# Two transformer blocks with mixed attention branches and product-key expert layers

A Trainium2 kernel in raw Bass, and a series of changes to it. Each change is traced through the code, then its result is given.

Weights stream through `ring`, four slots of 1024 values per partition; the Scalar engine (the Vector engine for the `DVE_SPLITS` steps) makes the high part `whi`, the GPSIMD or Vector engine the low part `wlo`, and `split_product` sums three matmuls per product. In `experts`, 32 u rounds of four tiles fill banks 0 and 1, and the Scalar engine applies the activation into `act`. The Vector engine builds one-hot operands with `hot`, the tensor engine turns them into gates in banks 6 and 7, and `apply` multiplies `act` in place, 32 token groups for each half of the rows. `left` and `rest_of` then split `act` into `shi` and `slo`, and 32 v rounds accumulate in banks 0 to 3. Semaphore counts order the engines: `slot_used`, `hi_ready` and `lo_ready` for weights, `gates_ready`, `gates_used`, `shi_ready` and `pair_ready` for gated rows.

## The inputs

The reference program's inputs, by name, type and shape:

~~~text
x: float32 [1, 256, 1024]
norm_attn: float32 [1, 1024]
w_in: float32 [1, 1024, 6656]
ret_q_norm: float32 [1, 64]
ret_k_norm: float32 [1, 64]
ret_group_norm: float32 [1, 1024]
sb_q_norm: float32 [1, 64]
sb_k_norm: float32 [1, 64]
w_branch_ret: float32 [1, 1024, 1024]
w_branch_sb: float32 [1, 512, 1024]
w_out: float32 [1, 1024, 1024]
norm_ffn: float32 [1, 1024]
peer_w_q: float32 [1, 1024, 2048]
peer_sub_keys_1: float32 [1, 128, 128]
peer_sub_keys_2: float32 [1, 128, 128]
peer_u: float32 [1, 16384, 1024]
peer_v: float32 [1, 16384, 1024]
norm1_g_2: float32 [1, 1024]
w_in_2: float32 [1, 1024, 3584]
rec_lb_logits_2: float32 [2, 512]
rec_norm_g_2: float32 [1, 512]
w_out_2: float32 [1, 1024, 1024]
norm2_g_2: float32 [1, 1024]
peer_wq_2: float32 [1, 1024, 2048]
peer_subkeys_2: float32 [1, 8, 2, 128, 128]
peer_u_2: float32 [1, 16384, 1024]
peer_v_2: float32 [1, 16384, 1024]
normf_g_2: float32 [1024]
~~~

## The kernel

This version passes the check below. Parts that the changes do not touch are left out, as marked.

~~~python
from contextlib import ExitStack
import numpy as np
import concourse.bass as bass
from concourse import mybir
P = 128
F32 = mybir.dt.float32
F16 = mybir.dt.float16
F32R = mybir.dt.float32r
U32 = mybir.dt.uint32
ALU = mybir.AluOpType
ACT = mybir.ActivationFunctionType
AX = mybir.AxisListType
D = 1024
S = 256
TT = S // P
KC = D // P
EPS = 1e-6
HEADS = 8
HD = 64
RDV = 128
REC_H = 4
TOPK = 16
NKEY = 128
SLOT = 1024
SC = 256
KH = SLOT // SC
HALVES = KC // KH
RING = 4
IN1 = [("rq", 0, 512), ("rk", 512, 512), ("rv", 1024, 1024), ("sq", 3072, 512), ("sk", 3584, 512),
       ("sv", 4096, 512), ("rg", 2048, 1024), ("ga", 4608, 1024), ("gb", 5632, 1024)]
IN2 = [("fr", 2048, 512), ("qr", 1536, 512), ("qa", 0, 512), ("ka", 512, 512), ("va", 1024, 512),
       ("ir", 2560, 512), ("gr", 3072, 512)]
def slots_of(groups):
    return [(n, o) for n, _, w in groups for o in range(0, w, SC)]
IN1_SLOTS, IN2_SLOTS = slots_of(IN1), slots_of(IN2)
N_EXP = NKEY * NKEY
E_TILES = N_EXP // P
ROUNDS = E_TILES // RING
Q_TILES = 2 * HEADS
HALF = NKEY // 2
HALF_ROUND = ROUNDS // 2
U_MID = 12
TOK = 8
GROUPS = S // TOK
GATE_SCALE = 2.0 ** 14
assert GROUPS == 2 * HALF_ROUND
POOL_PLACES, DVE_PLACES = (0, 2), (1, 3)
ORDER = [("in1", HALVES * len(IN1_SLOTS)), ("ret", HALVES * 4), ("sb", 4), ("out1", HALVES * 4), ("q1", Q_TILES),
         ("u1", E_TILES), ("v1", E_TILES), ("in2", HALVES * len(IN2_SLOTS)), ("out2", HALVES * 4), ("q2", Q_TILES),
         ("u2", E_TILES), ("v2", E_TILES)]
FIRST, N_SLOTS = {}, 0
for _name, _n in ORDER:
    FIRST[_name] = N_SLOTS
    N_SLOTS += _n
assert all(FIRST[_k] % RING == 0 for _k in ("q1", "u1", "v1", "in2", "q2", "u2", "v2")) and N_SLOTS % RING == 0
HEADNORM = (1, 3, 9, 11)
DVE_SPLITS = range(15, len(IN1_SLOTS))
def schedule1():
    steps = []
    for s in range(len(IN1_SLOTS)):
        steps.append(("proj", s))
        for i in range(4):
            if s == HEADNORM[i]:
                steps.append(("headnorm", i))
            if s == HEADNORM[i] + (4 if i < 2 else 3):
                steps.append(("headT", i))
        if 8 <= s < 8 + HEADS:
# ... lines 68 to 110 left out
def block_program(nc, weights, const1, const2, gains, keys_in, x, out):
    with ExitStack() as ctx:
        def sb(name, shape, dt=F32):
            return ctx.enter_context(nc.sbuf_tensor(name, shape, dt))
        def over_at(name, base, at, shape, dt=F32):
            return nc.alloc_sbuf_tensor_at(name, shape, dt, offset=offset_of[base] + at)
        def sem(name):
            return ctx.enter_context(nc.semaphore(name))
        offset_of = {}
        def placed(name, shape, dt=F32):
            offset_of[name] = nc.sbuf_base
            return sb(name, shape, dt)
        ring = sb("ring", [P, RING, SLOT])
        whi = sb("whi", [P, RING, SLOT], F32R)
        wlo = sb("wlo", [P, RING, SLOT], F32R)
        act = placed("act", [P, NKEY, S])
        xres = sb("xres", [P, TT, D])
        hT = placed("hT", [P, KC, S])
# ... lines 129 to 137 left out
        ps = ctx.enter_context(nc.psum_tensor("ps", [P, 8, 512], F32))
# ... lines 139 to 157 left out
        def carve(at, *shape):
            n = int(np.prod(shape))
            names = "abcd"[:len(shape)]
            ap = flat[:, at:at + n]
            if len(shape) > 1:
                ap = ap.rearrange(f"p ({' '.join(names)}) -> p {' '.join(names)}",
                                  **{c: k for c, k in zip(names[1:], shape[1:])})
            return ap, at + n
# ... lines 166 to 189 left out
        def col(n, *shape):
            nonlocal cc
            k = int(np.prod((n,) + shape))
            ap = c1[:, cc:cc + k]
            cc += k
            return ap
# ... lines 196 to 240 left out
        def mstat(h, k, t):
            return stat[:, 4, (h % 2) * 6 + 2 * k + t:(h % 2) * 6 + 2 * k + t + 1]
        def mstat2(h, k):
            return stat[:, 4, (h % 2) * 6 + 2 * k:(h % 2) * 6 + 2 * k + 2]
        def level(ap, l):
            h = 1 << (l - 1)
            if len(ap.shape) == 4:
                ap = ap.rearrange("p h t c -> p (h t c)")
            return ap.rearrange("p (n b) -> p n b", b=2 * h), h
# ... lines 250 to 333 left out
        def bank(i, a=0, b=512):
            return ps[:, i, a:b]
        def row(w, at):
            return ps[:, 4 + w // 2, bass.ds((w % 2) * S + at, TOK)]
        LEFT = {n: 4 * i for i, n in enumerate(("in1", "ret", "mix", "q1", "in2", "cat", "q2"))}
        @block.sync
        def _(sp):
            def load(k, j):
                sp.dma_start(ring[:, j, :], weights[k * RING + j]).then_inc(slot_in[j], 16)
# ... lines 343 to 355 left out
        def _(pool):
            def lows(first, end, places):
                with pool.Fori(first, end) as k:
                    for j in places:
                        pool.wait_ge(hi_ready[j], k + 1)
                        pool.tensor_tensor(wlo[:, j, :], ring[:, j, :], whi[:, j, :].bitcast(F32), ALU.subtract)\
                            .then_inc(lo_ready[j], 1)
# ... lines 363 to 371 left out
        N_TURN, N_CONST = 16 * 2, 16 * 4
        def tiles(ap):
            return ap.rearrange("p t (h c) -> p (t h) c", c=HD)
        @block.tensor
        def _(pe):
            def norm_transposes(k):
                pe.wait_ge(nxs, TT * (k + 1))
                for b in range(4):
                    for j in range(2):
                        for t in range(TT):
                            mm = pe.transpose(bank(b, j * S + t * P, j * S + (t + 1) * P),
                                              xs[:, t, (2 * b + j) * P:(2 * b + j + 1) * P], ident[:, :])
                    mm.then_inc(nT, 1)
            def turn16(src, k):
                for b in range(4):
                    for j in range(2):
                        for t in range(TT):
                            mm = pe.transpose(bank(b, j * S + t * P, j * S + (t + 1) * P), src(t, 2 * b + j),
                                              ident[:, :])
                    mm.then_inc(t_ready, 1)
            def split_product(dst, wide, narrow, start, stop):
                pe.matmul(dst, wide[0], narrow[0], start=start, stop=False, skip_group_check=True)
                pe.matmul(dst, wide[0], narrow[1], start=False, stop=False, skip_group_check=True)
                return pe.matmul(dst, wide[1], narrow[0], start=False, stop=stop, skip_group_check=True)
            def natural(lhs, i, u, wait, halves=HALVES, left=None):
                for half in range(halves):
# ... lines 398 to 401 left out
                    for t in range(TT):
                        for c in range(KH):
# ... lines 404 to 406 left out
                            mm = split_product(bank(4 + u % 2, t * SC, (t + 1) * SC),
                                               [l[:, kc, t * P:(t + 1) * P] for l in lhs],
                                               [w[:, j, c * SC:(c + 1) * SC] for w in (whi, wlo)], kc + t == 0,
                                               half == halves - 1 and c == KH - 1)
                    mm.then_inc(slot_used, 1)
            def columns(i, u, wait, left=None):
                for half in range(HALVES):
# ... lines 414 to 417 left out
                    for t in range(2):
                        for c in range(KH):
# ... lines 420 to 422 left out
                            mm = split_product(bank(4 + u % 2, t * S, (t + 1) * S),
                                               [w[:, j, c * SC + t * P:c * SC + (t + 1) * P] for w in (whi, wlo)],
                                               (hhi[:, kc, :], hlo[:, kc, :]), kc + t == 0, half == HALVES - 1 and c == KH - 1)
                    mm.then_inc(slot_used, 1)
            H = (hhi, hlo)
            def rows(h):
                return slice(HD * (h % 2), HD * (h % 2) + HD)
# ... lines 430 to 505 left out
            def attention2():
                base = len(IN1_SLOTS)
                pe.wait_ge(const2_in, 16)
                for what, i in schedule2():
# ... lines 510 to 530 left out
                    elif what == "m_values":
# ... lines 532 to 536 left out
                        w, v = mpT[:, i % 2, :], raw2["va"][:, :, i * HD:(i + 1) * HD]
                        pe.matmul(ps[rows(i), 2, 0:S], v[:, 0, :], w[:, 0:S], start=True, stop=False,
                                  skip_group_check=True)
                        pe.matmul(ps[rows(i), 2, P:S], v[:, 1, :], w[:, S:S + P], start=False, stop=True,
                                  skip_group_check=True).then_inc(m_out, 1)
                    elif what == "rec_level":
                        pe.wait_ge(g_qk, i + 1)
                        kl, ql = ((kk, colT["qr"].rearrange("p h (t c) -> p h t c", t=TT)) if i == 0 else (kL2, qL2) if i % 2
                                  else (kL, qL))
                        if i < 8:
                            for t in range(TT):
# ... lines 548 to 552 left out
                                mm.then_inc(g_s, 1)
                        else:
                            pe.wait_ge(g_sc, TT * 8 - 1)
                            for h in range(REC_H):
# ... lines 557 to 559 left out
                    elif what == "rec_values":
# ... lines 561 to 564 left out
                        for t in range(TT):
                            for h in range(REC_H):
                                mm = pe.matmul(bank(6 + t, h * P, (h + 1) * P), Ssum[:, t, h, :], ir[:, t, h * P:(h + 1) * P],
                                               start=True, stop=(t == 0))
                                if t:
                                    mm = pe.matmul(bank(6 + t, h * P, (h + 1) * P), Sx[:, h, :], ir[:, 0, h * P:(h + 1) * P],
                                                   start=False, stop=True)
                            mm.then_inc(g_y, 1)
                pe.wait_ge(g_out, 1)
# ... lines 574 to 579 left out
                for u in range(4):
                    natural(H, FIRST["out2"] + HALVES * u, 4 + u, o_used, left=LEFT["cat"] if u == 0 else None)
            def experts(b, keys):
                n = peer[b]
                first_q, first_u, first_v = FIRST[f"q{b + 1}"], FIRST[f"u{b + 1}"], FIRST[f"v{b + 1}"]
                def tile(j, dst, left=None):
                    for kc in range(KC):
                        if left is not None and kc % 2 == 0:
                            pe.wait_ge(left_ready, left + kc // 2 + 1)
                        c = slice(kc * P, (kc + 1) * P)
                        mm = split_product(dst, (whi[:, j, c], wlo[:, j, c]), (hhi[:, kc, :], hlo[:, kc, :]),
                                           kc == 0, kc == KC - 1)
                    mm.then_inc(slot_used, 1)
                for h in range(HEADS + 1):
                    if h < HEADS:
                        for c in range(2):
                            pe.wait_ge(lo_ready[(2 * h + c) % RING], (first_q + 2 * h + c) // RING + 1)
                            if h >= 2 and c == 0:
                                pe.wait_ge(n["q_copied"], h - 1)
                            tile((2 * h + c) % RING, bank(4 + h % 2, c * S, (c + 1) * S),
                                 LEFT[f"q{b + 1}"] if h + c == 0 else None)
                    if h:
                        g = h - 1
                        pe.wait_ge(n["q_copied"], g + 1)
                        if g >= 2:
                            pe.wait_ge(n["s_copied"], g - 1)
                        for t in range(TT):
                            for c in range(2):
                                kT = keys[:, c if b == 0 else 2 * g + c, :]
                                mm = pe.matmul(bank(6 + g % 2, (2 * t + c) * P, (2 * t + c + 1) * P),
                                               qT[:, g % 2, c, t * P:(t + 1) * P], kT, start=True, stop=True)
                        mm.then_inc(n["s_ready"], 1)
                def gates(k, base, c):
                    pe.wait_ge(n["hot_ready"], k * 2 + (base + c + 1))
                    if not (isinstance(k, int) and k * 2 + base + c < 2):
                        pe.wait_ge(n["gates_used"], k * 2 + (base + c - 1))
                    for q in range(TOK):
                        for w in range(2):
                            mm = pe.matmul(bank(6 + c, q * HALF, (q + 1) * HALF), hot2[:, c, q, :],
                                           hot1[:, c, w, q, :], start=(q + w == 0), stop=(w == 1), skip_group_check=True)
                    mm.then_inc(n["gates_ready"], 1)
                def u_round(k, first=False, gated=False):
                    for j in range(RING):
                        pe.wait_ge(lo_ready[j], k + (first_u // RING + 1))
                        if j % 2 == 0 and not first:
                            pe.wait_ge(n["gelu_done"], k * 2 + (j // 2 - 1))
                        tile(j, bank(j // 2, (j % 2) * S, (j % 2 + 1) * S))
                        if gated and j % 2:
                            gates(k, -GROUPS, j // 2)
                u_round(0, first=True)
                with pe.Fori(1, U_MID) as k:
                    u_round(k)
                pe.wait_ge(n["sel_ready"], 1)
                pe.wait_ge(n["s_copied"], HEADS)
                for w in range(3):
                    for t in range(TT):
                        mm = pe.transpose(bank(4 + w // 2, (w % 2) * S + t * P, (w % 2) * S + (t + 1) * P),
                                          esel[:, t, w, :, :].rearrange("p h k -> p (h k)"), ident[:, :])
                mm.then_inc(n["selT_ready"], 1)
                with pe.Fori(U_MID, HALF_ROUND) as k:
                    u_round(k)
                u_round(HALF_ROUND, gated=True)
                with pe.Fori(HALF_ROUND + 1, ROUNDS) as k:
                    u_round(k, gated=True)
                pe.wait_ge(n["gelu_done"], E_TILES // 2)
                def v_round(k, first=False, last=False, gated=False):
                    for j in range(RING):
                        pe.wait_ge(lo_ready[j], k + (first_v // RING + 1))
                        if j % 2 == 0:
                            pe.wait_ge(n["pair_ready"], k * 2 + (j // 2 + 1))
                        for t in range(TT):
                            for half in range(2):
                                c, a = slice(half * 512, (half + 1) * 512), slice(t * P, (t + 1) * P)
                                mm = split_product(bank(2 * t + half),
                                                   (shi[:, j // 2, j % 2, a], slo[:, j // 2, j % 2, a]),
                                                   (whi[:, j, c], wlo[:, j, c]), first and j == 0, last and j == RING - 1)
                        mm.then_inc(slot_used, 1)
                        if gated and j % 2:
                            gates(k, GROUPS, j // 2)
                v_round(0, first=True, gated=True)
                with pe.Fori(1, HALF_ROUND) as k:
                    v_round(k, gated=True)
                with pe.Fori(HALF_ROUND, ROUNDS - 1) as k:
                    v_round(k)
                v_round(ROUNDS - 1, last=True)
                pe.wait_ge(slot_used, first_v + E_TILES)
                pe.nop().then_inc(n["acc_ready"], 1)
            pe.wait_ge(turn_in, N_TURN)
            norm_transposes(0)
            pe.wait_ge(const_in, N_CONST)
            attention1()
            norm_transposes(1)
            experts(0, keys1)
            norm_transposes(2)
            attention2()
            norm_transposes(3)
            pe.wait_ge(keys2_in, 16)
            experts(1, keys2)
        @block.scalar
        def _(eng):
            steps = [0]
            def settle(ins):
                steps[0] += 1
                ins.then_inc(act_step, 1)
                eng.wait_ge(act_step, steps[0])
# ... lines 685 to 703 left out
            def highs_to(end):
                for m in range(split[0], end):
                    eng.wait_ge(slot_in[m % RING], 16 * (m // RING + 1))
                    if m >= RING:
                        eng.wait_ge(slot_used, m - RING + 1)
                    eng.activation(whi[:, m % RING, :], ring[:, m % RING, :], ACT.Copy).then_inc(hi_ready[m % RING], 1)
                split[0] = end
            def turned(k):
                for b in range(4):
                    eng.wait_ge(t_ready, 4 * k + b + 1)
                    eng.activation(hT[:, 2 * b:2 * b + 2, :], bank(b).rearrange("p (j c) -> p j c", j=2), ACT.Copy)\
                       .then_inc(t_copied, 1)
            def rows(h):
                return slice(HD * (h % 2), HD * (h % 2) + HD)
            FUNC = {"rg": ACT.Silu, "ga": ACT.Sigmoid, "gb": ACT.Sigmoid, "qr": ACT.Silu, "gr": ACT.Silu,
                    "fr": ACT.Sigmoid}
            def attention1():
                for what, i in schedule1():
                    if what == "proj":
                        name, off = IN1_SLOTS[i]
                        eng.wait_ge(slot_used, HALVES * (i + 1))
                        eng.activation(raw1[name][:, :, off:off + SC], bank(4 + i % 2).rearrange("p (t c) -> p t c", t=TT),
                                       FUNC.get(name, ACT.Copy)).then_inc(proj_copied, 1)
# ... lines 727 to 737 left out
                    elif what == "ret_values":
                        eng.wait_ge(rv_ready, i + 1)
                        eng.activation(rety[:, :, i, :], bank(6, 0, S).rearrange("p (t c) -> p t c", t=TT), ACT.Copy)\
                           .then_inc(rv_copied, 1)
                    elif what == "ret_norm" and i == 2:
                        eng.wait_ge(rg_var, 1)
                        eng.activation(stat[:, 4, :], stat[:, 5, :], ACT.Sqrt).then_inc(rg_std, 1)
# ... lines 745 to 761 left out
            def attention2():
# ... lines 763 to 765 left out
                for what, i in schedule2():
                    if what == "proj":
                        name, off = IN2_SLOTS[i]
                        u = base + i
                        eng.wait_ge(slot_used, FIRST["in2"] + HALVES * (i + 1))
                        dst = (colT[name][:, off // P:off // P + 2, :] if name in colT else raw2[name][:, :, off:off + SC])
                        eng.activation(dst, bank(4 + u % 2).rearrange("p (t c) -> p t c", t=2), FUNC.get(name, ACT.Copy))\
                           .then_inc(proj_copied, 1)
                        highs_to(FIRST["in2"] + HALVES * (i + 1) + RING)
                    elif what == "m_scores":
                        eng.wait_ge(m_max, i + 1)
                        for t in range(TT):
                            c = slice(0, P) if t == 0 else slice(P, P + S)
                            eng.activation(ml[:, i % 2, c], ml[:, i % 2, c], ACT.Exp, bias=mstat(i, 0, t),
                                           accum_out=mstat(i, 1, t)).then_inc(m_exp, 1)
# ... lines 781 to 788 left out
                    elif what == "rec_prep":
                        eng.wait_ge(g_f, 1)
                        eng.activation(dlt.rearrange("p h t c -> p (h t c)"), colT["fr"].rearrange("p h c -> p (h c)"),
                                       ACT.Ln).then_inc(g_log, 1)
                    elif what == "rec_decay" and i:
                        eng.wait_ge(g_dlt, i)
                        if i < 8:
                            v, h = level(dlt, i)
                            eng.activation(v[:, :, h:], v[:, :, h:], ACT.Exp)
                            eng.activation(v[:, :, 0:h], v[:, :, 0:h], ACT.Exp, scale=-1.0).then_inc(g_exp, 1)
                        else:
                            eng.activation(dlt[:, :, 0, :], dlt[:, :, 0, :], ACT.Exp, scale=-1.0)
                            eng.activation(dlt[:, :, 1, :], cum[:, :, 1, :], ACT.Exp).then_inc(g_exp, 1)
                    elif what == "rec_level" and i == 8:
                        eng.wait_ge(g_s, TT * 8 + 1)
                        eng.activation(Sx.rearrange("p h c -> p (h c)"), bank(6), ACT.Copy).then_inc(g_sx, 1)
# ... lines 805 to 817 left out
            def experts(b):
                n = peer[b]
                first_q, first_u, first_v = FIRST[f"q{b + 1}"], FIRST[f"u{b + 1}"], FIRST[f"v{b + 1}"]
                def high(m, j, k=0):
                    eng.wait_ge(slot_in[j], k * 16 + 16 * (m // RING + 1))
                    eng.wait_ge(slot_used, k * RING + (m - RING + 1))
                    eng.activation(whi[:, j, :], ring[:, j, :], ACT.Copy).then_inc(hi_ready[j], 1)
                for h in range(HEADS + 1):
                    if h < HEADS:
                        eng.wait_ge(slot_used, first_q + 2 * h + 2)
                        if h >= 2:
                            eng.wait_ge(n["s_ready"], h - 1)
                        eng.activation(qT[:, h % 2, :, :], bank(4 + h % 2).rearrange("p (c t) -> p c t", c=2), ACT.Copy)\
                           .then_inc(n["q_copied"], 1)
                        for c in range(2):
                            high(first_q + 2 * h + c + RING, (2 * h + c) % RING)
                    if h:
                        eng.wait_ge(n["s_ready"], h)
                        if h > 4:
                            eng.wait_ge(n["scores_used"], h - 4)
                        eng.activation(scores[:, (h - 1) % 4, :, :, :],
                                       bank(6 + (h - 1) % 2).rearrange("p (t c k) -> p t c k", t=TT, c=2), ACT.Copy)\
                           .then_inc(n["s_copied"], 1)
                def u_round(k):
                    for j in range(0, RING, 2):
                        high(first_u + j + RING, j, k)
                        high(first_u + j + 1 + RING, j + 1, k)
                        eng.activation(act[:, bass.ds(k * RING + j, 2), :], bank(j // 2).rearrange("p (e t) -> p e t", e=2),
                                       gelu).then_inc(n["gelu_done"], 1)
                def left(p, j):
                    eng.activation(shi[:, j, :, :], act[:, bass.ds(p * 2, 2), :], ACT.Copy).then_inc(n["shi_ready"], 1)
                gelu = ACT.Gelu_apprx_tanh if b == 0 else ACT.Gelu
                eng.preload_act_table(gelu)
                with eng.Fori(0, U_MID) as k:
                    u_round(k)
                eng.wait_ge(n["sums_ready"], 1)
                eng.activation(esel[:, :, 2, :, :].rearrange("p t h k -> p t (h k)"),
                               esel[:, :, 2, :, :].rearrange("p t h k -> p t (h k)"), ACT.Exp).then_inc(n["exp_ready"], 1)
                eng.preload_act_table(gelu)
                with eng.Fori(U_MID, ROUNDS) as k:
                    u_round(k)
                eng.wait_ge(n["gates_used"], GROUPS)
                left(0, 0)
                left(1, 1)
                def v_round(k):
                    for j in range(RING):
                        high(first_v + j + RING, j, k)
                        if j % 2:
                            left(k * 2 + (2 + j // 2), j // 2)
                with eng.Fori(0, HALF_ROUND - 1) as k:
                    v_round(k)
                eng.wait_ge(n["gates_used"], 2 * GROUPS)
                with eng.Fori(HALF_ROUND - 1, ROUNDS - 1) as k:
                    v_round(k)
                split[0] = first_v + E_TILES
            eng.dma_start(ident[:, :], gains["ident"]).then_inc(turn_in, 16)
            eng.dma_start(gcol[:, :, :], gains["gcol"]).then_inc(turn_in, 16)
            eng.wait_ge(turn_in, N_TURN)
            norm(0, x_in, 16 * TT)
            attention1()
            norm(1, o_used, 4)
            eng.wait_ge(const_in, N_CONST)
            experts(0)
            highs_to(FIRST["in2"] + RING)
            eng.wait_ge(peer[0]["done"], 4)
            eng.dma_start(c2, const2).then_inc(const2_in, 16)
            eng.dma_start(keys2, keys_in[1]).then_inc(keys2_in, 16)
            norm(2, peer[0]["done"], 4)
            attention2()
            norm(3, o_used, 8)
            experts(1)
# ... lines 889 to 899 left out
        def _(eng):
            steps = [0]
            def tick(ins):
                steps[0] += 1
                ins.then_inc(dve_step, 1)
            def settle(ins):
                tick(ins)
                eng.wait_ge(dve_step, steps[0])
# ... lines 908 to 925 left out
            def rest(b, src):
                c = slice(2 * b, 2 * b + 2)
                eng.tensor_tensor(hlo[:, c, :], src[:, c, :], hhi[:, c, :].bitcast(F32), ALU.subtract).then_inc(left_ready, 1)
            def split_left(b, src):
                c = slice(2 * b, 2 * b + 2)
                settle(eng.tensor_copy(hhi[:, c, :], src[:, c, :]))
                rest(b, src)
            def over(ap, n):
                return ap.unsqueeze(2).to_broadcast([P, ap.shape[1], n])
            def attention1():
                split = DVE_SPLITS[0] * HALVES + RING
                for what, i in schedule1():
                    if what == "proj" and i in DVE_SPLITS:
                        for m in range(split, split + HALVES):
                            eng.wait_ge(slot_in[m % RING], 16 * (m // RING + 1))
                            eng.wait_ge(slot_used, m - RING + 1)
                            eng.tensor_copy(whi[:, m % RING, :], ring[:, m % RING, :]).then_inc(hi_ready[m % RING], 1)
                        split += HALVES
                    elif what == "headnorm":
                        name = ("rq", "rk", "sq", "sk")[i]
                        X = tiles(raw1[name])
                        A, B = tiles(tmpA), tiles(tmpB)
# ... lines 948 to 956 left out
                        g = hgain[:, i:i + 1, :].to_broadcast([P, 16, HD])
                        last = eng.tensor_tensor(X, X, g, ALU.mult)
                        if i < 2:
                            settle(last)
                            X4, A4, B4 = (v.rearrange("p (t h) c -> p t h c", t=TT) for v in (X, A, B))
                            for t in range(TT):
# ... lines 963 to 968 left out
                            last = eng.tensor_tensor(X[:, :, H2:HD], B[:, :, 0:H2], A[:, :, H2:HD], ALU.add)
                        last.then_inc(hready, 1)
                    elif what == "ret_scores":
                        eng.wait_ge(rs_ready, i + 1)
# ... lines 973 to 975 left out
                    elif what == "ret_norm":
                        Y = rety.rearrange("p t h c -> p (t h) c")
                        A = xs.rearrange("p t (h c) -> p (t h) c", c=RDV)
# ... lines 979 to 1030 left out
                for u in range(8):
                    c = slice((u % 4) * SC, (u % 4 + 1) * SC)
                    y = bank(4 + u % 2).rearrange("p (t c) -> p t c", t=TT)
                    if u < 4:
                        eng.wait_ge(slot_used, FIRST["ret"] + HALVES * (u + 1))
                        eng.tensor_tensor(mixed[:, :, c], y, raw1["ga"][:, :, c], ALU.mult).then_inc(ya_used, 1)
                    else:
                        eng.wait_ge(slot_used, FIRST["sb"] + u - 4 + 1)
                        eng.tensor_tensor(tmpA[:, :, 0:SC], y, raw1["gb"][:, :, c], ALU.mult).then_inc(ya_used, 1)
                        eng.wait_ge(ya_used, u + 1)
                        last = eng.tensor_tensor(mixed[:, :, c], mixed[:, :, c], tmpA[:, :, 0:SC], ALU.add)
                        if u < 7:
                            settle(last)
                last.then_inc(mix_ready, 1)
                for b in range(4):
                    eng.wait_ge(t_copied, 4 + b + 1)
                    split_left(b, hT)
                residual(0)
            def residual(k):
                for u in range(4):
                    c = slice(u * SC, (u + 1) * SC)
                    eng.wait_ge(slot_used, FIRST[f"out{k + 1}"] + HALVES * (u + 1))
                    eng.tensor_tensor(xres[:, :, c], xres[:, :, c], bank(4 + u % 2).rearrange("p (t c) -> p t c", t=TT),
                                      ALU.add).then_inc(o_used, 1)
            def attention2():
# ... lines 1056 to 1068 left out
                for what, i in schedule2():
# ... lines 1070 to 1132 left out
                    elif what == "rec_squares":
                        Y = ry.rearrange("p t h c -> p (t h) c")
                        A = rt.rearrange("p t h c -> p (t h) c")
# ... lines 1136 to 1169 left out
            def experts(b):
                n = peer[b]
                first_v = FIRST[f"v{b + 1}"]
                for h in range(HEADS):
                    eng.wait_ge(n["s_copied"], h + 1)
                    for t in range(TT):
                        top16([scores[:, h % 4, t, c, :] for c in range(2)], [cand[:, 2, c * NKEY:(c + 1) * NKEY] for c in range(2)],
                              [val[:, c, :] for c in range(2)], [idx[:, t, h, c, :] for c in range(2)])
                        s = cand[:, 0, :]
                        last = eng.tensor_tensor(s.rearrange("p (a b) -> p a b", a=TOPK), over(val[:, 0, :], TOPK),
                                                 val[:, 1:2, :].to_broadcast([P, TOPK, TOPK]), ALU.add)
                        if t == TT - 1:
                            last.then_inc(n["scores_used"], 1)
                            eng.wait_ge(n["scores_used"], h + 1)
                        else:
                            settle(last)
                        top16([s], [cand[:, 1, :]], [top[:, t, h, :]], [pos[:, t, h, :]])
                hk = HEADS * TOPK
# ... lines 1188 to 1190 left out
                for t in range(TT):
# ... lines 1192 to 1196 left out
                    for c in range(2):
# ... lines 1198 to 1201 left out
                        settle(eng.tensor_reduce(esel[:, t, c, :, :].rearrange("p h k -> p (h k)"), eq, AX.X, ALU.add))
                    last = eng.tensor_tensor(esel[:, t, 2, :, :], top[:, t, :, :],
                                             top[:, t, :, 0:1].to_broadcast([P, HEADS, TOPK]), ALU.subtract)
                    if t == 0:
                        settle(last)
                last.then_inc(n["sums_ready"], 1)
                eng.wait_ge(n["exp_ready"], 1)
                g = esel[:, :, 2, :, :]
# ... lines 1210 to 1214 left out
                for t in range(TT):
                    last = eng.tensor_tensor(g[:, t], g[:, t], over(stat[:, 1, t * HEADS:(t + 1) * HEADS], TOPK), ALU.mult)
                    if t == 0:
                        tick(last)
                last.then_inc(n["sel_ready"], 1)
                eng.wait_ge(n["selT_ready"], 1)
                settle(eng.tensor_copy(ghi, bank(5, 0, S)))
                eng.tensor_tensor(bank(5, S, 2 * S), bank(5, 0, S), ghi, ALU.subtract).then_inc(n["rows_ready"], 1)
                eng.wait_ge(n["rows_ready"], 1)
                def hot(k, c, base, half, j):
                    at = k * (2 * TOK) + c * TOK
                    eng.tensor_tensor(eq1[:, j], iota[:, half * HALF:(half + 1) * HALF].unsqueeze(1).to_broadcast([P, TOK, HALF]),
                                      over(row(0, at), HALF), ALU.is_equal).then_inc(n["eq_ready"], 1)
                    eng.tensor_tensor(hot2[:, j], iota[:, :].unsqueeze(1).to_broadcast([P, TOK, NKEY]), over(row(1, at), NKEY),
                                      ALU.is_equal)
                    eng.wait_ge(n["eq_ready"], k * 2 + (base + c + 1))
                    eng.tensor_tensor(hot1[:, j, 0], eq1[:, j], over(row(2, at), HALF), ALU.mult)
                    eng.tensor_tensor(hot1[:, j, 1], eq1[:, j], over(row(3, at), HALF), ALU.mult).then_inc(n["hot_ready"], 1)
                def apply(k, c, base, half, j):
                    eng.wait_ge(n["gates_ready"], k * 2 + (base + c + 1))
                    a = act[:, half * HALF:(half + 1) * HALF, bass.ds(k * (2 * TOK) + c * TOK, TOK)]
                    eng.tensor_tensor(a, bank(6 + j).rearrange("p (q k) -> p k q", q=TOK), a, ALU.mult)\
                       .then_inc(n["gates_used"], 1)
                hot(0, 0, 0, 0, 0)
                hot(0, 1, 0, 0, 1)
                eng.wait_ge(n["gelu_done"], E_TILES // 4)
                with eng.Fori(0, HALF_ROUND - 1) as k:
                    for c in range(2):
                        apply(k, c, 0, 0, c)
                        hot(k, c + 2, 0, 0, c)
                last_k = HALF_ROUND - 1
                for c in range(2):
                    apply(last_k, c, 0, 0, c)
                    hot(0, c, GROUPS, 1, c)
                eng.wait_ge(n["gates_used"], GROUPS)
                def rest_of(p, j):
                    eng.wait_ge(n["shi_ready"], p + 1)
                    eng.tensor_tensor(slo[:, j, :, :], act[:, bass.ds(p * 2, 2), :], shi[:, j, :, :].bitcast(F32), ALU.subtract)\
                       .then_inc(n["pair_ready"], 1)
                def low(k, j):
                    eng.wait_ge(hi_ready[j], k + (first_v // RING + 1))
                    eng.tensor_tensor(wlo[:, j, :], ring[:, j, :], whi[:, j, :].bitcast(F32), ALU.subtract)\
                       .then_inc(lo_ready[j], 1)
                rest_of(0, 0)
                rest_of(1, 1)
                eng.wait_ge(n["gelu_done"], E_TILES // 2)
                with eng.Fori(0, HALF_ROUND - 1) as k:
                    for c in range(2):
                        apply(k, c, GROUPS, 1, c)
                        hot(k, c + 2, GROUPS, 1, c)
                        rest_of(k * 2 + (2 + c), c)
                for c in range(2):
                    apply(last_k, c, GROUPS, 1, c)
                eng.wait_ge(n["gates_used"], 2 * GROUPS)
                for c in range(2):
                    rest_of(2 * last_k + 2 + c, c)
                with eng.Fori(HALF_ROUND, ROUNDS - 1) as k:
                    for c in range(2):
                        low(k, DVE_PLACES[c])
                        rest_of(k * 2 + (2 + c), c)
                for c in range(2):
                    low(ROUNDS - 1, DVE_PLACES[c])
                eng.wait_ge(n["acc_ready"], 1)
                for a in range(4):
                    c = slice((a % 2) * 512, (a % 2 + 1) * 512)
                    eng.scalar_tensor_tensor(xres[:, a // 2, c], bank(a), 1.0 / GATE_SCALE, xres[:, a // 2, c], ALU.mult, ALU.add)\
                       .then_inc(n["done"], 1)
            eng.wait_ge(turn_in, N_TURN)
            eng.wait_ge(x_in, 16 * TT)
            norm(0)
            eng.wait_ge(const_in, N_CONST)
            attention1()
            norm(1)
            experts(0)
            norm(2)
            attention2()
            norm(3)
            experts(1)
            eng.wait_ge(fin_sq, TT)
            eng.tensor_scalar(stat[:, 1, 0:TT], stat[:, 0, 0:TT], 1.0 / D, EPS, ALU.mult, ALU.add).then_inc(fin_var, 1)
# ... lines 1295 to 1313 left out
    def decay(key, query):
        d = query - key
        return np.where(d >= 0, np.exp(lg[:, None, None] * np.maximum(d, 0)), 0.0)
# ... lines 1317 to 1323 left out
    def alibi(q, k):
        return np.where(k <= q, -slopes[:, None, None] * (q - k), -1.0e30)
# ... lines 1326 to 1334 left out
def rows_of(v):
    return np.broadcast_to(np.asarray(v).reshape(1, -1), (P, np.asarray(v).size))
def slot_rows(w):
    r, c = w.shape
    return w.reshape(r // P // KH, KH, P, c // SC, SC).transpose(3, 0, 2, 1, 4).reshape(-1, P, SLOT)
def slot_tiles(w):
    return w.reshape(-1, P, KC, P).transpose(0, 3, 2, 1).reshape(-1, P, SLOT)
def kernel(**inputs):
    import concourse.bacc as _bacc
    from concourse.bass_utils import run_bass_kernel_spmd as _run
    w = {k: np.asarray(v) for k, v in inputs.items()}
    in1, in2 = w["w_in"][0], w["w_in_2"][0]
# ... lines 1347 to 1372 left out
    ap = {k: nc.dram_tensor("in_" + k, v.shape, mybir.dt.from_np(v.dtype), kind="ExternalInput").ap() for k, v in arrays.items()}
    out = nc.dram_tensor("out", (1, S, D), F32, kind="ExternalOutput").ap()
# ... lines 1375 to 1378 left out
~~~

## The check

Each version is built for the chip and then run in the instruction-level simulator with its race detector on. The run must end, and the outputs must be finite and agree with the reference within bounds. A version can fail by a data race (a PSUM bank conflict among them), a semaphore race, a deadlock, NaN or inf, wrong values, a read of memory that it has not written, or a refusal by the build. The simulator fills memory that was never written with NaN and refuses most reads of bytes that still belong to an earlier tile.

## Change 1, to the kernel above

~~~diff
--- before.py
+++ after.py
@@ -1267,13 +1267,12 @@
                     apply(last_k, c, GROUPS, 1, c)
                 eng.wait_ge(n["gates_used"], 2 * GROUPS)
                 for c in range(2):
+                    low(HALF_ROUND, DVE_PLACES[c])
                     rest_of(2 * last_k + 2 + c, c)
                 with eng.Fori(HALF_ROUND, ROUNDS - 1) as k:
                     for c in range(2):
-                        low(k, DVE_PLACES[c])
+                        low(k + 1, DVE_PLACES[c])
                         rest_of(k * 2 + (2 + c), c)
-                for c in range(2):
-                    low(ROUNDS - 1, DVE_PLACES[c])
                 eng.wait_ge(n["acc_ready"], 1)
                 for a in range(4):
                     c = slice((a % 2) * 512, (a % 2 + 1) * 512)
~~~

The change has the Vector engine call `low` for round `HALF_ROUND` ahead of each of the first two second-half `rest_of` calls, then for round `k + 1` in the loop, and drops the closing `low` calls. Two things are to be checked: whether each `hi_ready` count awaited by `low` is reachable without a later `rest_of`, and whether `wlo` at `DVE_PLACES` is rewritten only after its previous tile's matmuls have read it.

`low(16, 1)` awaits the `hi_ready[1]` increment of the Scalar engine's `high(first_v + j + RING, j, k)` with j = 1, k = 15. That `high` follows the wait for 64 on `gates_used`, met by `apply` calls already ahead of `low`, and needs `slot_used` at `first_v + 62`. Tensor round 15 needs `pair_ready` at 31 and 32; the two opening `rest_of` calls and 15 trips of two give 32. In each later trip the Scalar engine issues `high` for places 0 and 1, `left(2k + 2, 0)`, `high` for places 2 and 3, `left(2k + 3, 1)`. The Vector engine follows that order, and round k's tiles need from the Vector engine only the previous trip's `low` and `rest_of`.

`low(k + 1, j)` overwrites `wlo[:, j, :]`. Its `hi_ready[j]` count comes after a wait for `slot_used` at `first_v + 4k + j + 1`, raised by the last matmul of round k's tile j. The Trainium skill's page "TensorE: Matmul & The Clock Gate" states that matmuls complete in program order, so every reader has finished. Rounds 16 to 31 still get one `low` per place, so `lo_ready` counts are kept.

Verdict: it passes the check.

Result: the version passed the check.

## Change 2, to the kernel above

This one passes the check and is taken as given; a later change starts from it.

~~~diff
--- before.py
+++ after.py
@@ -838,12 +838,14 @@
                         eng.activation(scores[:, (h - 1) % 4, :, :, :],
                                        bank(6 + (h - 1) % 2).rearrange("p (t c k) -> p t c k", t=TT, c=2), ACT.Copy)\
                            .then_inc(n["s_copied"], 1)
+                def open_pair(k, j):
+                    eng.activation(act[:, bass.ds(k * RING + j, 2), :], bank(j // 2).rearrange("p (e t) -> p e t", e=2),
+                                   gelu).then_inc(n["gelu_done"], 1)
                 def u_round(k):
                     for j in range(0, RING, 2):
                         high(first_u + j + RING, j, k)
                         high(first_u + j + 1 + RING, j + 1, k)
-                        eng.activation(act[:, bass.ds(k * RING + j, 2), :], bank(j // 2).rearrange("p (e t) -> p e t", e=2),
-                                       gelu).then_inc(n["gelu_done"], 1)
+                        open_pair(k, j)
                 def left(p, j):
                     eng.activation(shi[:, j, :, :], act[:, bass.ds(p * 2, 2), :], ACT.Copy).then_inc(n["shi_ready"], 1)
                 gelu = ACT.Gelu_apprx_tanh if b == 0 else ACT.Gelu
~~~

## Change 3, on top of change 2

This one passes the check and is taken as given; a later change starts from it.

~~~diff
--- before.py
+++ after.py
@@ -44,6 +44,7 @@
 GROUPS = S // TOK
 GATE_SCALE = 2.0 ** 14
 assert GROUPS == 2 * HALF_ROUND
+EACH_GATED, LAST_GATED = (0, 2), (0, 1)
 POOL_PLACES, DVE_PLACES = (0, 2), (1, 3)
 ORDER = [("in1", HALVES * len(IN1_SLOTS)), ("ret", HALVES * 4), ("sb", 4), ("out1", HALVES * 4), ("q1", Q_TILES),
          ("u1", E_TILES), ("v1", E_TILES), ("in2", HALVES * len(IN2_SLOTS)), ("out2", HALVES * 4), ("q2", Q_TILES),
@@ -618,14 +619,14 @@
                             mm = pe.matmul(bank(6 + c, q * HALF, (q + 1) * HALF), hot2[:, c, q, :],
                                            hot1[:, c, w, q, :], start=(q + w == 0), stop=(w == 1), skip_group_check=True)
                     mm.then_inc(n["gates_ready"], 1)
-                def u_round(k, first=False, gated=False):
+                def u_round(k, first=False, gate_after=()):
                     for j in range(RING):
                         pe.wait_ge(lo_ready[j], k + (first_u // RING + 1))
                         if j % 2 == 0 and not first:
                             pe.wait_ge(n["gelu_done"], k * 2 + (j // 2 - 1))
                         tile(j, bank(j // 2, (j % 2) * S, (j % 2 + 1) * S))
-                        if gated and j % 2:
-                            gates(k, -GROUPS, j // 2)
+                        if j in gate_after:
+                            gates(k, -GROUPS, gate_after.index(j))
                 u_round(0, first=True)
                 with pe.Fori(1, U_MID) as k:
                     u_round(k)
@@ -638,27 +639,30 @@
                 mm.then_inc(n["selT_ready"], 1)
                 with pe.Fori(U_MID, HALF_ROUND) as k:
                     u_round(k)
-                u_round(HALF_ROUND, gated=True)
-                with pe.Fori(HALF_ROUND + 1, ROUNDS) as k:
-                    u_round(k, gated=True)
-                pe.wait_ge(n["gelu_done"], E_TILES // 2)
-                def v_round(k, first=False, last=False, gated=False):
+                u_round(HALF_ROUND, gate_after=EACH_GATED)
+                with pe.Fori(HALF_ROUND + 1, ROUNDS - 1) as k:
+                    u_round(k, gate_after=EACH_GATED)
+                u_round(ROUNDS - 1, gate_after=LAST_GATED)
+                def v_round(k, first=False, last=False, gate_after=()):
                     for j in range(RING):
                         pe.wait_ge(lo_ready[j], k + (first_v // RING + 1))
                         if j % 2 == 0:
                             pe.wait_ge(n["pair_ready"], k * 2 + (j // 2 + 1))
-                        for t in range(TT):
+                        for t in ((1, 0) if first and j == 0 else (0, 1)):
+                            if first and j == 0 and t == 0:
+                                pe.wait_ge(n["gelu_done"], E_TILES // 2)
                             for half in range(2):
                                 c, a = slice(half * 512, (half + 1) * 512), slice(t * P, (t + 1) * P)
                                 mm = split_product(bank(2 * t + half),
                                                    (shi[:, j // 2, j % 2, a], slo[:, j // 2, j % 2, a]),
                                                    (whi[:, j, c], wlo[:, j, c]), first and j == 0, last and j == RING - 1)
                         mm.then_inc(slot_used, 1)
-                        if gated and j % 2:
-                            gates(k, GROUPS, j // 2)
-                v_round(0, first=True, gated=True)
-                with pe.Fori(1, HALF_ROUND) as k:
-                    v_round(k, gated=True)
+                        if j in gate_after:
+                            gates(k, GROUPS, gate_after.index(j))
+                v_round(0, first=True, gate_after=EACH_GATED)
+                with pe.Fori(1, HALF_ROUND - 1) as k:
+                    v_round(k, gate_after=EACH_GATED)
+                v_round(HALF_ROUND - 1, gate_after=LAST_GATED)
                 with pe.Fori(HALF_ROUND, ROUNDS - 1) as k:
                     v_round(k)
                 v_round(ROUNDS - 1, last=True)
@@ -856,20 +860,30 @@
                 eng.activation(esel[:, :, 2, :, :].rearrange("p t h k -> p t (h k)"),
                                esel[:, :, 2, :, :].rearrange("p t h k -> p t (h k)"), ACT.Exp).then_inc(n["exp_ready"], 1)
                 eng.preload_act_table(gelu)
-                with eng.Fori(U_MID, ROUNDS) as k:
+                with eng.Fori(U_MID, ROUNDS - 1) as k:
                     u_round(k)
+                k = ROUNDS - 1
+                high(first_u + RING, 0, k)
+                high(first_u + 1 + RING, 1, k)
+                open_pair(k, 0)
+                high(first_u + 2 + RING, 2, k)
                 eng.wait_ge(n["gates_used"], GROUPS)
                 left(0, 0)
                 left(1, 1)
-                def v_round(k):
+                eng.wait_ge(slot_used, first_u + E_TILES)
+                open_pair(k, 2)
+                high(first_u + 3 + RING, 3, k)
+                def v_round(k, gated=0):
                     for j in range(RING):
                         high(first_v + j + RING, j, k)
+                        if j == 1 and gated:
+                            eng.wait_ge(n["gates_used"], gated)
                         if j % 2:
                             left(k * 2 + (2 + j // 2), j // 2)
                 with eng.Fori(0, HALF_ROUND - 1) as k:
                     v_round(k)
-                eng.wait_ge(n["gates_used"], 2 * GROUPS)
-                with eng.Fori(HALF_ROUND - 1, ROUNDS - 1) as k:
+                v_round(HALF_ROUND - 1, gated=2 * GROUPS)
+                with eng.Fori(HALF_ROUND, ROUNDS - 1) as k:
                     v_round(k)
                 split[0] = first_v + E_TILES
             eng.dma_start(ident[:, :], gains["ident"]).then_inc(turn_in, 16)
@@ -1269,13 +1283,12 @@
                     apply(last_k, c, GROUPS, 1, c)
                 eng.wait_ge(n["gates_used"], 2 * GROUPS)
                 for c in range(2):
+                    low(HALF_ROUND, DVE_PLACES[c])
                     rest_of(2 * last_k + 2 + c, c)
                 with eng.Fori(HALF_ROUND, ROUNDS - 1) as k:
                     for c in range(2):
-                        low(k, DVE_PLACES[c])
+                        low(k + 1, DVE_PLACES[c])
                         rest_of(k * 2 + (2 + c), c)
-                for c in range(2):
-                    low(ROUNDS - 1, DVE_PLACES[c])
                 eng.wait_ge(n["acc_ready"], 1)
                 for a in range(4):
                     c = slice((a % 2) * 512, (a % 2 + 1) * 512)
~~~

## Change 4, to the kernel above

~~~diff
--- before.py
+++ after.py
@@ -1245,7 +1245,7 @@
                 last_k = HALF_ROUND - 1
                 for c in range(2):
                     apply(last_k, c, 0, 0, c)
-                    hot(0, c, GROUPS, 1, c)
+                hot(0, 0, GROUPS, 1, 0)
                 eng.wait_ge(n["gates_used"], GROUPS)
                 def rest_of(p, j):
                     eng.wait_ge(n["shi_ready"], p + 1)
@@ -1257,6 +1257,7 @@
                        .then_inc(lo_ready[j], 1)
                 rest_of(0, 0)
                 rest_of(1, 1)
+                hot(0, 1, GROUPS, 1, 1)
                 eng.wait_ge(n["gelu_done"], E_TILES // 2)
                 with eng.Fori(0, HALF_ROUND - 1) as k:
                     for c in range(2):
~~~

The change makes both last first-half `apply` calls run before `hot(0, 0, GROUPS, 1, 0)`, and moves `hot(0, 1, GROUPS, 1, 1)` after the two opening `rest_of` calls. Two things are to be checked: whether `shi_ready` can reach the counts awaited by `rest_of` without that second `hot`, and whether `eq_ready` and `hot_ready` still count groups in the order in which `gates` reads `hot1` and `hot2`.

`left(0, 0)` and `left(1, 1)` raise `shi_ready` to 2 after the Scalar engine's u rounds and `eng.wait_ge(n["gates_used"], GROUPS)`. The 32 increments are 15 trips of two `apply` calls plus the last two, all ahead of the moved `hot`. The last `apply` awaits `gates_ready` 32; its `gates` call, after the final u tile, needs `hot_ready` 32, given by the 2 opening and 30 looped first-half `hot` calls, and `gates_used` 30. No second-half `hot` enters that chain, so both `rest_of` calls finish and the moved `hot` runs.

`hot(0, 0, GROUPS, 1, 0)` makes the 33rd increments of `eq_ready` and `hot_ready`, the moved call the 34th, and the loop's `hot(k, c + 2, GROUPS, 1, c)` starts with the 35th. `gates(0, GROUPS, 0)` awaits 33 and reads index 0; `gates(0, GROUPS, 1)` awaits 34 and reads `hot1[:, 1]` and `hot2[:, 1]`. Each wait therefore meets its own group. Index 1 was last read by the matmuls that raised `gates_ready` to 32, which `apply(last_k, 1, 0, 0, 1)` awaited ahead of the rewrite.

Verdict: it passes the check.

Result: the version passed the check.

## Change 5, on top of change 3

~~~diff
--- before.py
+++ after.py
@@ -1261,7 +1261,7 @@
                 last_k = HALF_ROUND - 1
                 for c in range(2):
                     apply(last_k, c, 0, 0, c)
-                    hot(0, c, GROUPS, 1, c)
+                hot(0, 0, GROUPS, 1, 0)
                 eng.wait_ge(n["gates_used"], GROUPS)
                 def rest_of(p, j):
                     eng.wait_ge(n["shi_ready"], p + 1)
@@ -1273,6 +1273,7 @@
                        .then_inc(lo_ready[j], 1)
                 rest_of(0, 0)
                 rest_of(1, 1)
+                hot(0, 1, GROUPS, 1, 1)
                 eng.wait_ge(n["gelu_done"], E_TILES // 2)
                 with eng.Fori(0, HALF_ROUND - 1) as k:
                     for c in range(2):
~~~

The change runs both last first-half `apply` calls before the first second-half `hot`, and puts the second `hot` after `rest_of(0, 0)` and `rest_of(1, 1)`. Two things are to be checked: whether `rest_of(1, 1)` can complete without the tensor engine passing the `gates` call that needs the moved `hot`, and whether `hot1[:, 1]` and `hot2[:, 1]` are rewritten only after their previous `gates` matmuls finish.

The moved `hot` supplies the 34th `hot_ready`, awaited by `gates(0, GROUPS, 1)` after tile 2 of v round 0. `rest_of(1, 1)` awaits `shi_ready` 2, from `left(1, 1)`. On the Scalar engine that `left` follows `high(first_u + 2 + RING, 2, k)`, which needs the third u tile of round 31, and the wait for `gates_used` 32. The third u tile needs `gelu_done` 62, complete after round 30. The 32nd `gates` stands after the second u tile and needs `hot_ready` 32 and `gates_used` 30, both from the first half. `rest_of(1, 1)` thus depends on no tensor work after u round 31, and no v tile or v `gates` lies in its chain.

`hot1[:, 1]` and `hot2[:, 1]` last held group 31, read by `gates(31, -GROUPS, 1)`, whose last matmul raises `gates_ready` to 32. `apply(last_k, 1, 0, 0, 1)` awaits 15 * 2 + 1 + 1 = 32 and precedes the moved `hot` on the Vector queue. Matmuls complete in program order, as the Trainium skill's page "TensorE: Matmul & The Clock Gate" states, so all 16 matmuls of that group have read their operands before the rewrite.

Verdict: it passes the check.

Result: the version passed the check.
